# A change to a kernel

A Trainium2 kernel in raw Bass. Each change is traced through the code before it is run; then its result is given, and at the end why.

## The inputs

From the reference program:

~~~python
D_MODEL = 1024
BATCH = 1
SEQ = 1024
DEPTH = 1
N_MIXERS = 4
GROUP_W = D_MODEL // N_MIXERS
D_MIX = N_MIXERS * GROUP_W
NORM_EPS = 1e-6
POOL_WINDOWS = (2, 4, 8, 16)
POOL_CG = GROUP_W // 4
HEAD_DIM = 64
ATT_HEADS = GROUP_W // HEAD_DIM
ATT_KV_HEADS = 2
ATT_WINDOW = 128
ATT_BLOCK = 128
CONV_W = 3
RWKV_HEAD = 64
RWKV_HEADS = GROUP_W // RWKV_HEAD
LORA_W = 32
LORA_A = 32
LORA_V = 32
LORA_G = 64
RWKV_GN_EPS = 64e-5
N_A = GROUP_W
N_B = (ATT_HEADS + 2 * ATT_KV_HEADS) * HEAD_DIM
N_C = 3 * GROUP_W
N_D = 3 * GROUP_W + LORA_W + LORA_A + LORA_G
N_IN = N_A + N_B + N_C + N_D
N_GROUPS = 4
EXP_PER_GROUP = 8
N_EXPERTS = N_GROUPS * EXP_PER_GROUP
TOP_K_IN_GROUP = 2
D_EXPERT = 128
kernel_name = 'hybrid_parallel_heads_hmoe'
~~~

The reference program's inputs, by name, type and shape:

~~~text
x: float32 [1, 1024, 1024]
c: float32 [1, 1024]
w_ada: float32 [1, 1024, 6144]
b_ada: float32 [1, 6144]
norm1_g: float32 [1, 1024]
norm2_g: float32 [1, 1024]
w_in: float32 [1, 1024, 2432]
w_out: float32 [1, 1024, 1024]
pool_w: float32 [1, 4, 64, 64]
pool_scale: float32 [1, 256]
attn_sinks: float32 [1, 4]
conv_w: float32 [1, 3, 256]
rwkv_mu: float32 [1, 896]
rwkv_w0: float32 [1, 256]
rwkv_w2: float32 [1, 32, 256]
rwkv_a0: float32 [1, 256]
rwkv_a2: float32 [1, 32, 256]
rwkv_g2: float32 [1, 64, 256]
rwkv_k_k: float32 [1, 256]
rwkv_k_a: float32 [1, 256]
rwkv_r_k: float32 [1, 256]
rwkv_ln_g: float32 [1, 256]
rwkv_ln_b: float32 [1, 256]
rwkv_v0: float32 [0, 256]
rwkv_v1: float32 [0, 256, 32]
rwkv_v2: float32 [0, 32, 256]
moe_w_grp: float32 [1, 1024, 4]
moe_b_grp: float32 [1, 4]
moe_w_exp: float32 [1, 1024, 32]
moe_b_exp: float32 [1, 32]
moe_w_gate: float32 [1, 32, 1024, 128]
moe_w_up: float32 [1, 32, 1024, 128]
moe_w_down: float32 [1, 32, 128, 1024]
final_g: float32 [1024]
~~~

## The kernel

This version passes the check below. Parts that the changes do not touch are left out, as marked.

~~~python
from contextlib import ExitStack
import numpy as np
import concourse.bass as bass
from concourse import mybir
F32 = mybir.dt.float32
I32 = mybir.dt.int32
U32 = mybir.dt.uint32
ALU = mybir.AluOpType
ACT = mybir.ActivationFunctionType
AX = mybir.AxisListType
ds = bass.ds
P = 128
D = 1024
T = 1024
KD = D // P
NT = T // P
HD = 64
CH = 64
PAD = 16
TW = T + PAD
EPS = 1e-6
GN_EPS = 64e-5
E = 32
GROUPS = 4
EPG = E // GROUPS
FE = 128
CAP = P
OVT = (2 * T - 1) // CAP
TILES = E + OVT
OOB = 1 << 20
NEG = -1e30
B_R, B_K, B_V, B_LORA, B_POOL, B_Q, B_KEY, B_VAL, B_BG, B_CG, B_XI = 0, 2, 4, 6, 7, 9, 11, 12, 13, 15, 17
NB = 19
ORDER = [B_Q, B_Q + 1, B_KEY, B_VAL, B_POOL, B_POOL + 1, *range(B_BG, NB), *range(B_R, B_POOL)]
N_ATT, N_POOL, N_CONV = 4, 6, 12
MIXED = range(N_CONV, NB)
SLOT0 = 5
COL_POOL, COL_ATT, COL_CONV, COL_RWKV = 0, 256, 768, 1536
ZB = 7
# ... lines 40 to 42 left out
TURNS = NT // 2
def front_norm(m):
    return (1, 2, 4, 6)[m]
def tail_norm(m):
    return (3, 5, 7, 8)[m]
class Chain:
    def __init__(self, eng, sem):
        self.eng, self.sem, self.base, self.n, self.loop = eng, sem, 0, 0, None
    def at(self):
        return self.base + self.n if self.loop is None else self.loop[0] * self.loop[1] + (self.base + self.n)
    def note(self, ins):
        ins.then_inc(self.sem, 1)
        self.n += 1
    def wait(self):
        self.eng.wait_ge(self.sem, self.at())
    def step(self, ins):
        self.note(ins)
        self.wait()
    def enter(self, reg, per):
        self.base, self.n, self.loop = self.base + self.n, 0, (reg, per)
    def leave(self, turns):
        per = self.loop[1]
        assert self.n == per, (self.n, per)
        self.base, self.n, self.loop = self.base + per * turns, 0, None
def build(nc, w, out):
    ctx = ExitStack()
    with ctx:
        def sb(name, shape, dt=F32):
            return ctx.enter_context(nc.sbuf_tensor(name, shape, dt))
        def sem(name):
            return ctx.enter_context(nc.semaphore(name))
        PS = [ctx.enter_context(nc.psum_tensor(f"bank{i}", [P, 512], F32)) for i in range(8)]
        xn2_d = nc.dram_tensor("xn2_d", [T, D], F32, kind="Internal")
        y_d = nc.dram_tensor("y_d", [2 * T, D], F32, kind="Internal")
        REG_P = sb("REG_P", [P, NB * TW])
        REG_W = sb("REG_W", [P, 15360])
        REG_Y = sb("REG_Y", [P, 8192])
        def area(reg, at, *shape):
            n = int(np.prod(shape))
            v = reg[:, at:at + n]
            names = "abcd"[:len(shape)]
            if len(shape) > 1:
                v = v.rearrange(f"p ({' '.join(names)}) -> p {' '.join(names)}", **dict(zip(names, shape)))
            return v, at + n
        pT = REG_P[:, :].rearrange("p (b t) -> p b t", b=NB)
        hT, o = area(REG_W, 0, KD, T)
        A_ATT = o
        xin, o = area(REG_W, o, 2, D)
        xn, o = area(REG_W, o, 2, D)
        A_WIN = 15360 - 2 * KD * P
# ... lines 93 to 118 left out
        KR, o = area(REG_W, o, 2, 2, W2)
# ... lines 120 to 128 left out
        HB = (2, 4)
        bt, o = area(REG_P, TW * 7, 2, 4 * HD)
        kt, o = area(REG_P, o, 2, 4 * HD)
        vt_, o = area(REG_P, o, 2, 4 * HD)
        wk, o = area(REG_P, o, 8, 2, HD)
        uz, o = area(REG_P, o, 8, 2, HD)
        ab, o = area(REG_P, o, 8, 2, HD)
        ak, o = area(REG_P, o, 8, 2, HD)
# ... lines 137 to 144 left out
        def wo_at(k, h):
            return wo_a[:, k, h * 512:(h + 1) * 512] if k < KD - 2 else wo_b[:, k - (KD - 2), h * 512:(h + 1) * 512]
        def zt(b0, b1, m):
            return pT[:, b0:b1, PAD + m * W2:PAD + (m + 1) * W2]
# ... lines 149 to 228 left out
        S = sb("S", [P, 5, 2, HD])
        G = sb("G", [P, 2, 2, 2, HD])
# ... lines 231 to 238 left out
        def eid_view(i):
            return eidt[0:1, ds(i, 1)]
        def mskb():
            return msk[:, :, :].rearrange("p a t -> p (a t)").unsqueeze(1).to_broadcast([P, 4, 2 * CH])
        def identb(n):
            return identq[:, :].unsqueeze(1).to_broadcast([P, n, CH])
# ... lines 245 to 281 left out
            def row(n, r, k):
                return sp.dma_start(prow[r:r + k, :], v[n])
            sp.dma_start(cc[:, :], v["c"].rearrange("b (p k) -> (b p) k", k=KD)).then_inc(s["ld_c"], 16)
            def load_ada(b):
                sp.dma_start(ada[:, b], ada_v[:, :, b * 512:(b + 1) * 512]).then_inc(s_ada[b], 16)
            def load_x(j):
                sp.dma_start(xin[:, j % 2], xd[j * P:(j + 1) * P, :]).then_inc(s_x[j % 2], 16)
# ... lines 289 to 349 left out
            def load_expert(u, e):
                for dst, src in ((wg, wg_v), (wu, wu_v), (wd, wd_v)):
                    view = src[:, e] if isinstance(e, int) else src[:, ds(e, 1)]
                    d_ = dst[:, u] if isinstance(e, int) else dst[:, u:u + 1]
                    sp.dma_start(d_, view).then_inc(s_w[u], 16)
# ... lines 355 to 376 left out
            def load_outputs(j):
                for n in range(2):
                    sp.dma_start(yab[:, j % 4, n], y_d[n * T + j * P:n * T + (j + 1) * P, :]).then_inc(s_w[j % 4], 16)
# ... lines 380 to 389 left out
        def _(gp):
            ch = Chain(gp, s["chain_pool"])
            def keep(o_, in_, pattern, base, cm, op=ALU.is_ge, fill=0.0):
                ch.step(gp.affine_select(out=o_, in_=in_, compare_op=op, fill=fill, base=base, pattern=pattern,
                                         channel_multiplier=cm))
            ch.note(gp.memset(ident[:, :], 0.0))
# ... lines 396 to 412 left out
            for c in range(2):
                rr = slice(CH * c, CH * c + CH)
                ch.step(gp.tensor_copy(msk[rr, :, :], mskf[rr, :, rr]))
                ch.step(gp.tensor_copy(lmask[rr, :, :], lmf[rr, :, rr]))
# ... lines 417 to 424 left out
            ch.step(gp.memset(rmask[:, :], 1.0))
            ch.step(gp.memset(rmask[:, 0:512:CH], 0.0))
            ch.step(gp.iota(cnti[:, :], pattern=[[1, PAD]], base=1, channel_multiplier=0))
            for c in range(2):
# ... lines 429 to 434 left out
            gp.memset(tbl[:, :, :], OOB).then_inc(s["sel_ready"], 1)
            def power(out_, in_, n, ready, done, count):
                gp.wait_ge(s[ready], count)
                gp.tensor_tensor(out_, in_, mhalf[:, 0:n], ALU.pow).then_inc(s[done], 1)
            for j in range(NT):
                power(rs[:, j % 2:j % 2 + 1], ss[:, j % 2:j % 2 + 1], 1, "ms_ready", "rstd_ready", j + 1)
# ... lines 441 to 448 left out
            for c in range(2):
                u = pT[:, B_POOL + c]
                src, dst, steps = u, pm1, 2 + 2 * c
                for n in range(steps):
                    sh = 1 << n
                    ch.step(gp.tensor_tensor(dst[:, PAD:], src[:, PAD:], src[:, PAD - sh:TW - sh], ALU.add))
                    if n >= steps - 2:
                        h = n - (steps - 2)
                        r = slice(64 * h, 64 * h + 64)
                        wdt = float(2 * sh)
                        ch.note(gp.tensor_scalar(pmd[r, c, PAD:], dst[r, 2 * PAD:], 1.0 / wdt, None, ALU.mult))
# ... lines 460 to 475 left out
            def norm_power(k):
                power(nrp[:, :], nrm[:, :], 8, "w_nrm", "w_nrp", k)
            def turn(m):
                for l in range(1, 6):
                    if l == 1:
                        gp.wait_ge(s["w_ab"], 2 * m + 2)
                    elif l >= 3:
                        gp.wait_ge(s["w_t1p"], 10 * m + 2 * (l - 2))
                    gp.tensor_tensor(bl[:, l % 2], ab[:, :, 0, :], lmask[:, l:l + 1, :].to_broadcast([P, 8, CH]), ALU.mult)\
                        .then_inc(s["w_bl"], 1)
                    if l == 2 and m > 0:
                        norm_power(tail_norm(m - 1))
                if m + 1 < TURNS:
                    norm_power(front_norm(m + 1))
# ... lines 490 to 500 left out
            def tview(e, c):
                if isinstance(e, int):
                    return tbl[:, e, c:c + 1]
                return tbl[:, ds(e, 1), c:c + 1].rearrange("p o f -> p (o f)")
            last_row, last_out = gp.to_reg(T - 1), gp.to_reg(2 * T - 1)
            def pause():
                ch.note(gp.tensor_tensor(junk[:, :], mhalf[:, 0:1], mhalf[:, 0:1], ALU.mult))
            def gather(e, par):
                row_ = e if isinstance(e, int) else gp.snap(e)
                if not isinstance(e, int) or e >= 2:
                    gp.wait_ge(s["m_tx"], e - 1)
                ch.step(gp.tensor_copy(idx[:, par:par + 1], tview(row_, 1)))
                pause()
                gp.indirect_dma_start(out=xg[:, par], out_offset=None, in_=xn2_d[:, :],
                                      in_offset=bass.IndirectOffsetOnAxis(ap=idx[:, par:par + 1], axis=0),
                                      bounds_check=last_row, oob_is_err=False).then_inc(s_gx[par], 16)
            def scatter(e, par):
                row_ = e if isinstance(e, int) else gp.snap(e)
                gp.wait_ge(s["m_ya"], e + 1)
                gp.wait_ge(s["m_yd"], e + 1)
                ch.step(gp.tensor_copy(idx[:, 2 + par:3 + par], tview(row_, 0)))
                pause()
                gp.indirect_dma_start(out=y_d[:, :], out_offset=bass.IndirectOffsetOnAxis(ap=idx[:, 2 + par:3 + par], axis=0),
                                      in_=yo[:, par], in_offset=None, bounds_check=last_out,
                                      oob_is_err=False).then_inc(s_sc[par], 16)
            gather(0, 0)
            gather(1, 1)
# ... lines 528 to 535 left out
            def gather_overflow(tile):
                row_ = tile if isinstance(tile, int) else gp.snap(tile)
                ch.step(gp.tensor_copy(idx[:, 0:1], tview(row_, 1)))
                pause()
                gp.indirect_dma_start(out=xg[:, 0], out_offset=None, in_=xn2_d[:, :],
                                      in_offset=bass.IndirectOffsetOnAxis(ap=idx[:, 0:1], axis=0),
                                      bounds_check=last_row, oob_is_err=False).then_inc(s["ov_g"], 16)
            for e in (28, 29):
                scatter(e, e % 2)
# ... lines 545 to 553 left out
            with gp.Fori(0, n_ov) as i:
# ... lines 555 to 560 left out
                gp.indirect_dma_start(out=y_d[:, :], out_offset=bass.IndirectOffsetOnAxis(ap=idx[:, 2:3], axis=0),
                                      in_=yo[:, 0], in_offset=None, bounds_check=last_out,
                                      oob_is_err=False).then_inc(s["ov_sc"], 16)
                gp.wait_ge(s["ov_sc"], i * 16 + 16)
                gather_overflow(i + (E + 1))
                gp.sem_inc(s["ov_go"], 1)
            gp.sem_inc(s["f_go"], 1)
            def add_outputs(j):
                gp.wait_ge(s_w[j % 4], 48 * (E // 4) + 32 * (j // 4 + 1))
                gp.tensor_tensor(yab[:, j % 4, 0], yab[:, j % 4, 0], yab[:, j % 4, 1], ALU.add).then_inc(s["f_a"], 1)
# ... lines 571 to 577 left out
        def _(pe):
            def mm(o_, l, r, start=True, stop=True):
                return pe.matmul(o_, l, r, start=start, stop=stop, skip_group_check=True)
            def columns(out_, sums, n):
                for q in range(n):
                    last = mm(out_[:, q:q + 1], sums[:, q * P:(q + 1) * P], ones[:, 0:1])
                return last
# ... lines 585 to 602 left out
            pe.wait_ge(s["mod1_ready"], 1)
            def project(par, loads, done, mid=None):
                pe.wait_ge(s_win[par], loads)
                if done is not None:
                    pe.wait_ge(s["proj_act"], done)
                    pe.wait_ge(s["proj_dve"], done)
                for k in range(KD):
                    if k == KD // 2 and mid is not None:
                        mid()
                    for h in range(2):
                        last = mm(PS[2 * par + h][:, :], win[:, par, k, :], hT[:, k, h * 512:(h + 1) * 512], k == 0, k == KD - 1)
                last.then_inc(s["proj_ps"], 1)
            def scores(nb):
                first = isinstance(nb, int) and nb == 0
                k0 = 1 if first else 0
                ks = slice(nb * P + (PAD - P * (1 - k0)), nb * P + PAD + P) if isinstance(nb, int) else \
                    ds(nb * P + (PAD - P), 2 * P)
                pe.wait_ge(s["att_q"], nb + 1)
# ... lines 621 to 631 left out
            def flip_probs(nb, par, nxt=True):
                k0 = 1 if isinstance(nb, int) and nb == 0 else 0
                pe.wait_ge(s["att_pn"], nb + 1)
                if nxt:
                    pe.wait_ge(s["att_nm"], nb + 2)
                for h in range(4):
                    for kb in range(k0, 2):
                        last = pe.transpose(PS[4 + h // 2][:, ((h % 2) * 2 + kb) * P:((h % 2) * 2 + kb + 1) * P],
                                            sc[:, par, h, kb * P:(kb + 1) * P], ident[:, :])
                last.then_inc(s["att_tp"], 1)
            def outputs(nb, par):
                k0 = 1 if isinstance(nb, int) and nb == 0 else 0
                pe.wait_ge(s["att_v"], nb + 1)
                pe.wait_ge(s["att_tpa"], nb + 1)
                pe.wait_ge(s["att_tpd"], nb + 1)
                if isinstance(nb, int) and nb == NT - 1:
                    pe.wait_ge(s["att_y"], nb)
                for h in range(4):
# ... lines 650 to 654 left out
            def sums(nb, gates):
                pe.wait_ge(s["acb_ready"], nb * 2 + 2)
                pe.wait_ge(s["att_v"], nb + 1)
                if gates:
                    last = mm(PS[6][:, :], ones[:, :], acb.rearrange("p a b -> p (a b)"))
                else:
                    last = columns(PS[6][:, 0:4], acb.rearrange("p a b -> p (a b)"), 4)
                last.then_inc(s["mod2_ps"], 1)
# ... lines 663 to 668 left out
            def beside(g, u, gates):
                outputs(g * 2 + u, u)
                scores(g * 2 + (2 + u))
                project((1 + u) % 2, g * 32 + 32 * (4 + u), g * 2 + (6 + u),
                        lambda: (flip_probs(g * 2 + (1 + u), (1 + u) % 2), sums(g * 2 + (2 + u), gates)))
            with pe.Fori(0, 2) as g:
                for u in range(2):
                    beside(g, u, False)
            for u in range(2):
                beside(2, u, True)
            outputs(6, 0)
            project(1, 32 * 7, 12, lambda: flip_probs(7, 1, False))
            outputs(7, 1)
            project(0, 32 * 8, 13)
# ... lines 683 to 696 left out
            pe.wait_ge(s["pool_y"], 4)
            def hb(h):
                return slice(64 * (h % 2), 64 * (h % 2) + 64)
            def cr(c):
                return slice(64 * c, 64 * c + 64)
            def lora_w(m):
                pe.wait_ge(s["w_tanh"], m + 1)
                if m > 0:
                    pe.wait_ge(s["w_w1"], m)
                for p in range(2):
                    last = mm(PS[6][:, p * W2:(p + 1) * W2], lor[0:32, p * P:(p + 1) * P], lt[0:32, :])
                last.then_inc(s["w_lora"], 1)
            def lora_a(m):
                if m > 0:
                    pe.wait_ge(s["w_bon"], m)
                for p in range(2):
                    last = mm(PS[7][:, p * W2:(p + 1) * W2], lor[32:64, p * P:(p + 1) * P],
                              pT[32:64, B_LORA, PAD + m * W2:PAD + (m + 1) * W2])
                last.then_inc(s["w_lora"], 1)
            def lora_g(m):
                pe.wait_ge(s["w_sg"], m + 1)
                pe.wait_ge(s["w_tha"], m + 1)
                for p in range(2):
                    last = mm(PS[7][:, p * W2:(p + 1) * W2], lor[64:128, p * P:(p + 1) * P], lt[64:128, :])
                last.then_inc(s["w_lora"], 1)
            def norm_sums(k, squares):
                pe.wait_ge(s["w_sq"], k)
                if k > 1:
                    pe.wait_ge(s["w_nrT"], k - 1)
                for n in range(2):
                    for p in range(2):
                        c = n * 4 + p * 2
                        last = mm(PS[4][:, c:c + 2], squares[:, p, n * P:(n + 1) * P], bones[:, 0:P:64])
                last.then_inc(s["w_ss"], 1)
            def norm_flip(k):
                pe.wait_ge(s["w_nrp"], k)
                pe.transpose(PS[4][0:8, P:2 * P], nrp[:, :], ident[:, :]).then_inc(s["w_nrt"], 1)
            def norm_back(k, mean=0):
                pe.wait_ge(s["w_nrT"], k)
                if k > 1:
                    pe.wait_ge(s["w_nbu"], k - 1)
                if mean:
                    pe.wait_ge(s["w_yc"], mean)
                for p in range(2):
                    for n in range(2):
                        last = mm(PS[5][:, p * W2 + n * P:p * W2 + (n + 1) * P], sel[:, n * 2 + p, :], nrT[:, :])
                last.then_inc(s["w_nrb"], 1)
            def mean_sums(m):
                pe.wait_ge(s["w_y"], 2 * m + 2)
                if m + 1 < TURNS:
                    pe.wait_ge(s["w_nbu"], front_norm(m + 1))
                mm(PS[5][:, :], bones[:, :], yb.rearrange("p a t -> p (a t)")).then_inc(s["w_mean"], 1)
            def flip_in(bank, src, count):
                for n in range(2):
                    for p in range(2):
                        last = pe.transpose(PS[bank][:, (2 * n + p) * P:(2 * n + p + 1) * P], src(p, slice(n * P, (n + 1) * P)),
                                            ident[:, :])
                last.then_inc(s["w_tok"], 1)
            def pairs(left, m, done):
                for q in range(2):
                    for n in range(2):
                        for hh in range(2):
                            for c in range(2):
                                h, tk = 2 * hh + q, slice(n * P + CH * c, n * P + CH * c + CH)
                                at = (n * 2 + hh) * P
                                last = mm(PS[q][cr(c), at:at + P].rearrange("p (a t) -> p a t", a=2),
                                          left[hb(h), hh, tk], KR[hb(h), hh, :, tk])
                    last.then_inc(s[done], 1)
            def blocks(bank, n, left, right, done, wide=HD):
                for h in range(4):
                    for c in range(2):
                        last = mm(PS[bank][cr(c), h * wide:(h + 1) * wide], left[cr(c), n * 4 + h, :], right(n * 4 + h, cr(c)))
                last.then_inc(s[done], 1)
            def turn(m):
                def wait(name, per, k):
                    pe.wait_ge(s[name], m * per + k)
                more, tail = m + 1 < TURNS, m > 0
                wait("w_ops", 1, 1)
                if tail:
                    pe.wait_ge(s["w_y"], 2 * m)
                pairs(Bt, m, "w_abp")
                pe.wait_ge(s["w_S"], 4 * m) if tail else None
                flip_in(2, lambda p, tk: Bt[:, p, tk], 0)
                flip_in(3, lambda p, tk: Kt[:, p, tk], 0)
                if tail:
                    mean_sums(m - 1)
                wait("w_ab", 2, 2)
                pairs(Kt, m, "w_akp")
                wait("w_tka", 4, 1)
                flip_in(2, lambda p, tk: pT[:, B_V + p, PAD + m * W2 + tk.start:PAD + m * W2 + tk.stop], 0)
                wait("w_tka", 4, 2)
                flip_in(3, lambda p, tk: KR[:, p, 0, tk], 0)
                wait("w_gg", 1, 1)
                for p in range(2):
                    last = mm(PS[7][:, p * W2:(p + 1) * W2], brk[:, p, :], rk[:, p, :])
                last.then_inc(s["w_bonp"], 1)
                wait("w_x1", 1, 1)
                wait("w_tka", 4, 4)
                for n in range(2):
                    blocks(2 + n, n, xT, lambda i, r: identq[r, :], "w_xp")
                wait("w_ak", 2, 2)
                for n in range(2):
                    for h in range(4):
                        for c in range(2):
                            i = n * 4 + h
                            last = mm(PS[6][cr(c), i * HD:(i + 1) * HD], ak[cr(c), i, 0, :],
                                      vt_[cr(c), n, h * HD:(h + 1) * HD])
                last.then_inc(s["w_w1p"], 1)
                if tail:
                    norm_sums(tail_norm(m - 1), sqt)
                for l in range(1, 6):
                    for n in range(2):
                        wait("w_xa", 10, 2 * (l - 1) + n + 1)
                        wait("w_bl", 5, l)
                        blocks(n, n, bl[:, l % 2], lambda i, r: xx[r, i, :], "w_t1p")
                    if more and l == 2:
                        lora_w(m + 1)
                    if tail and l == 3:
                        norm_flip(tail_norm(m - 1))
                    if more and l == 3:
                        lora_a(m + 1)
                    if tail and l == 4:
                        norm_back(tail_norm(m - 1), m)
                    if more and l == 4:
                        norm_sums(front_norm(m + 1), sq)
                        lora_g(m + 1)
                    for n in range(2):
                        wait("w_t1", 10, 2 * (l - 1) + n + 1)
                        if l > 1:
                            wait("w_xta", 10, 2 * (l - 2) + n + 1)
                        if l < 5:
                            blocks(n, n, xT, lambda i, r: t1[r, i, :], "w_x2p")
                        blocks(2 + n, n, t1, lambda i, r: xT[r, i, :], "w_x2t")
                wait("w_w1", 1, 1)
                for n in range(2):
                    wait("w_xta", 10, 8 + n + 1)
                    blocks(n, n, xT, lambda i, r: wk[r, i].rearrange("p a d -> p (a d)"), "w_uzp", P)
                wait("w_uz", 2, 2)
                for c in range(2):
                    for n in range(2):
                        for h in range(4):
                            i, at = n * 4 + h, (n * 2 + h // 2) * HD
                            mm(PS[2 + c][hb(h), at:at + HD], uz[cr(c), i, 1, :], ab[cr(c), i, 1, :])
                            last = mm(PS[2 + c][hb(h), 256 + at:256 + at + HD], uz[cr(c), i, 1, :],
                                      bt[cr(c), n, h * HD:(h + 1) * HD])
                    last.then_inc(s["w_rgp"], 1)
                for c in range(2):
                    for n in range(2):
                        for h in range(4):
                            i, at = n * 4 + h, (n * 2 + h // 2) * HD
                            o_ = PS[c][hb(h), at:at + HD]
                            mm(o_, uz[cr(c), i, 0, :], ab[cr(c), i, 1, :], n == 0 and h < 2, False)
                            last = mm(o_, vt_[cr(c), n, h * HD:(h + 1) * HD], ak[cr(c), i, 1, :], False, False)
                    last.then_inc(s["w_pre"], 1)
                if more:
                    norm_flip(front_norm(m + 1))
                for c in range(2):
                    wait("w_G", 2, c + 1)
                    wait("w_re", 2, c + 1)
                    for n in range(2):
                        for h in range(4):
                            i, at = n * 4 + h, (n * 2 + h // 2) * HD
                            o_ = PS[2 + c][hb(h), at:at + HD]
                            mm(o_, bt[cr(c), n, h * HD:(h + 1) * HD], uz[cr(c), i, 0, :], n == 0 and h < 2, False)
                            last = mm(o_, kt[cr(c), n, h * HD:(h + 1) * HD], vt_[cr(c), n, h * HD:(h + 1) * HD], False, False)
                    last.then_inc(s["w_pre"], 1)
                if more:
                    norm_back(front_norm(m + 1))
                wait("w_pre", 4, 4)
                for n in range(2):
                    for c in range(2):
                        i = 4 * m + 2 * n + c
                        if i > 0:
                            pe.wait_ge(s["w_S"], i)
                        for h in range(4):
                            at = (n * 2 + h // 2) * HD
                            last = mm(PS[2 + c][hb(h), at:at + HD], G[hb(h), n, c, h // 2, :], S[hb(h), i % 5, h // 2, :], False, True)
                        last.then_inc(s["w_hp"], 1)
                        for h in range(4):
                            at = (n * 2 + h // 2) * HD
                            last = mm(PS[c][hb(h), at:at + HD], S[hb(h), i % 5, h // 2, :], re_[hb(h), n, h // 2, c, :], False, True)
                        if n == 1:
                            last.then_inc(s["w_yp"], 1)
            lora_w(0)
            lora_a(0)
            norm_sums(front_norm(0), sq)
            lora_g(0)
            norm_flip(front_norm(0))
            norm_back(front_norm(0))
            for m in range(TURNS):
                turn(m)
            mean_sums(TURNS - 1)
            norm_sums(tail_norm(TURNS - 1), sqt)
            norm_flip(tail_norm(TURNS - 1))
            norm_back(tail_norm(TURNS - 1), TURNS)
            pe.wait_ge(s["w_yT"], TURNS)
            pe.wait_ge(s["wo_ld"], 32)
            pe.wait_ge(s["ld_wr"], 16 * 4)
            def out_main(j):
                if j >= 2:
                    pe.wait_ge(s["op_x1"], j - 1)
                for k in range(KD):
                    for h in range(2):
                        last = mm(PS[2 * (j % 2) + h][:, :], yT[:, k, j * P:(j + 1) * P], wo_at(k, h),
                                  k == 0, k == KD - 1)
                last.then_inc(s["op_ps"], 1)
# ... lines 903 to 930 left out
            def ex_t(e, par, pre="m_", gsem=None, gcount=None, wait_free=True):
                pe.wait_ge(gsem, gcount)
                if wait_free:
                    pe.wait_ge(s[pre + "xa"], e)
                    pe.wait_ge(s[pre + "xd"], e)
                for k in range(KD):
                    last = pe.transpose(PS[k // 4][:, (k % 4) * P:(k % 4 + 1) * P], xg[:, par, k * P:(k + 1) * P], ident[:, :])
                last.then_inc(s[pre + "tx"], 1)
            def ex_gu(e, par, u, pre="m_", wsem=None, wcount=None, wait_free=True):
                pe.wait_ge(s[pre + "xa"], e + 1)
                pe.wait_ge(s[pre + "xd"], e + 1)
                pe.wait_ge(wsem, wcount)
                if wait_free:
                    pe.wait_ge(s[pre + "act"], e - 1)
                for i, wt in enumerate((wg, wu)):
                    for k in range(KD):
                        last = mm(PS[2 + par][:, i * P:(i + 1) * P], wt[:, u, k, :], xt[:, par, k, :], k == 0, k == KD - 1)
                last.then_inc(s[pre + "gu"], 1)
            def ex_dn(e, par, u, pre="m_", wait_free=True):
                pe.wait_ge(s[pre + "act"], e + 1)
                if wait_free:
                    pe.wait_ge(s[pre + "ya"], e - 1)
                    pe.wait_ge(s[pre + "yd"], e - 1)
                for h in range(2):
                    last = mm(PS[4 + 2 * par + h][:, :], ac[:, par, :], wd[:, u, h * 512:(h + 1) * 512])
                last.then_inc(s[pre + "dn"], 1)
            ex_t(0, 0, gsem=s_gx[0], gcount=16, wait_free=False)
            ex_t(1, 1, gsem=s_gx[1], gcount=16)
            ex_gu(0, 0, 0, wsem=s_w[0], wcount=48, wait_free=False)
            def turn(e, u1, gcount_, wcount_, first):
                ex_t(e + 1, (u1 + 1) % 2, gsem=s_gx[(u1 + 1) % 2], gcount=gcount_)
                ex_gu(e, u1 % 2, u1 % 4, wsem=s_w[u1 % 4], wcount=wcount_, wait_free=not first)
                ex_dn(e - 1, (u1 - 1) % 2, (u1 - 1) % 4, wait_free=not first)
            turn(1, 1, 32, 48, True)
            ex_t(3, 1, gsem=s_gx[1], gcount=32)
            ex_gu(2, 0, 2, wsem=s_w[2], wcount=48)
            ex_dn(1, 1, 1, wait_free=False)
            with pe.Fori(0, 7) as g:
                for u in range(4):
                    turn(g * 4 + (3 + u), 3 + u, g * 32 + 16 * ((4 + u) // 2 + 1), g * 48 + 48 * ((3 + u) // 4 + 1), False)
            ex_gu(31, 1, 3, wsem=s_w[3], wcount=48 * 8)
            ex_dn(30, 0, 2)
# ... lines 973 to 976 left out
            with pe.Fori(0, n_ov) as i:
                ex_t(i + E, 0, "m_", s["ov_g"], i * 16 + 16, False)
                ex_gu(i + E, 0, 0, "m_", s["ov_w"], i * 48 + 48, False)
                ex_dn(i + E, 0, 0, "m_", False)
        @block.scalar
        def _(act):
            def fn(o_, i_, f=ACT.Copy, **kw):
                return act.activation(o_, i_, f, **kw)
            act.wait_ge(s["ld_c"], 16)
            fn(ct[:, :], cc[:, :], ACT.Tanh, scale=0.5).then_inc(s["silu_t"], 1)
            def square(j):
                act.wait_ge(s_x[j % 2], 16 * (j // 2 + 1))
                fn(xn[:, j % 2], xin[:, j % 2], ACT.Square, accum_out=ss[:, j % 2:j % 2 + 1]).then_inc(s["ss_ready"], 1)
# ... lines 990 to 1000 left out
            def projected(i, par, blk=None):
                act.wait_ge(s["proj_ps"], i + 1)
                dst = pT[:, ORDER[i], PAD:PAD + 512] if blk is None else \
                    pT[:, ds(blk, 1), PAD:PAD + 512].rearrange("p o t -> p (o t)")
                if blk is None and i in MIXED:
                    b = ORDER[i]
                    fn(dst, PS[2 * par][:, :], scale=om[:, b:b + 1]).then_inc(s["proj_act"], 1)
                else:
                    fn(dst, PS[2 * par][:, :]).then_inc(s["proj_act"], 1)
            def queries(nb):
                first = isinstance(nb, int) and nb == 0
                k0 = 1 if first else 0
                tok = slice(nb * P + PAD, nb * P + PAD + P) if isinstance(nb, int) else ds(nb * P + PAD, P)
                at = slice(nb * P + PAD - P * (1 - k0), nb * P + PAD + P) if isinstance(nb, int) else ds(nb * P + (PAD - P), 2 * P)
                if not first:
                    act.wait_ge(s["att_qk"], nb)
                    act.wait_ge(s["att_vps"], nb)
                for kv in range(2):
                    r = slice(64 * kv, 64 * kv + 64)
                    fn(qz[r, 2 * kv:2 * kv + 2, :], pT[r, B_Q:B_Q + 2, tok], scale=float(HD) ** -0.5)
                fn(vs[:, k0 * P:], pT[:, B_VAL, at]).then_inc(s["att_q"], 1)
            def values(nb, par):
                k0 = 1 if isinstance(nb, int) and nb == 0 else 0
                act.wait_ge(s["att_vps"], nb + 1)
                fn(vt[:, par, k0:, :], PS[6][:, k0 * P:256].rearrange("p (a b) -> p a b", b=P)).then_inc(s["att_v"], 1)
            def exps(nb, par):
                k0 = 1 if isinstance(nb, int) and nb == 0 else 0
                act.wait_ge(s["att_nm"], nb + 1)
                for h in range(4):
                    fn(sc[:, par, h, k0 * P:], sc[:, par, h, k0 * P:], ACT.Exp, bias=nm[:, h:h + 1], accum_out=sm[:, h:h + 1])
                fn(es[:, :], es[:, :], ACT.Exp).then_inc(s["att_p"], 1)
            def flipped(nb):
                k0 = 1 if isinstance(nb, int) and nb == 0 else 0
                act.wait_ge(s["att_tp"], nb + 1)
                fn(ptT[:, 0:2, k0:, :], PS[4][:, :].rearrange("p (h a b) -> p h a b", h=2, b=P)[:, :, k0:, :])\
                    .then_inc(s["att_tpa"], 1)
# ... lines 1037 to 1081 left out
            def rates(m):
                for i, (dst, done) in enumerate(((lw, "w_th"), (aa, "w_tha"))):
                    act.wait_ge(s["w_lora"], 3 * m + i + 1)
                    for p in range(2):
                        last = fn(dst[:, p], PS[6 + i][:, p * W2:(p + 1) * W2], ACT.Tanh, scale=0.5,
                                  bias=hp[:, 2 * i + p:2 * i + p + 1])
                    last.then_inc(s[done], 1)
            def out_gate(m):
                act.wait_ge(s["w_lora"], 3 * m + 3)
                fn(gg[:, m % 3].rearrange("p a t -> p (a t)"), PS[7][:, :]).then_inc(s["w_gg"], 1)
            def decays(m):
                act.wait_ge(s["w_L"], m + 1)
                fn(Pc, Lc, ACT.Exp)
                fn(Pm, Lm, ACT.Exp)
                fn(iP, Lc, ACT.Exp, scale=-1.0).then_inc(s["w_exp"], 1)
            def squares(m):
                act.wait_ge(s["w_yc"], m + 1)
                fn(sqt, yb, ACT.Square).then_inc(s["w_sq"], 1)
            def turn(m):
                def wait(name, per, k):
                    act.wait_ge(s[name], m * per + k)
                more, tail = m + 1 < TURNS, m > 0
                for i, (dst, bank) in enumerate(((bt, 2), (kt, 3), (vt_, 2))):
                    wait("w_tok", 4, i + 1)
                    fn(dst.rearrange("p n d -> p (n d)"), PS[bank][:, :]).then_inc(s["w_tka"], 1)
# ... lines 1107 to 1115 left out
                for l in range(1, 6):
                    for n in range(2):
# ... lines 1118 to 1122 left out
                        fn(xT[:, 4 * n:4 * n + 4, :], PS[2 + n][:, 0:256].rearrange("p (h t) -> p h t", h=4))\
                            .then_inc(s["w_xta"], 1)
                    if more and l == 1:
                        squash(m + 1)
                    if more and l == 3:
                        rates(m + 1)
                    if more and l == 4:
                        out_gate(m + 1)
                for n in range(2):
                    wait("w_uzp", 2, n + 1)
                    fn(uz[:, 4 * n:4 * n + 4].rearrange("p h a d -> p (h a d)"), PS[n][:, :], scale=-1.0).then_inc(s["w_uz"], 1)
                if more:
                    decays(m + 1)
# ... lines 1136 to 1152 left out
            squares(TURNS - 1)
            def modulated(dst, j, count, tr, done, bank=4):
                act.wait_ge(s[tr], count)
                for k in range(4):
                    last = fn(dst[:, k, :], PS[bank][:, k * P:(k + 1) * P], ACT.Identity, scale=s2[:, k:k + 1],
                              bias=mod[:, M_SH2 + k:M_SH2 + k + 1])
                last.then_inc(s[done], 1)
            for j in range(NT):
                act.wait_ge(s["op_x1"], j + 1)
# ... lines 1162 to 1169 left out
            def gate(e):
                if isinstance(e, int):
                    return tbl[:, e, 2:3].bitcast(F32)
                return tbl[:, ds(e, 1), 2:3].rearrange("p o f -> p (o f)").bitcast(F32)
            def hidden(e, par, pre="m_", free=True):
                act.wait_ge(s[pre + "gu"], e + 1)
                if free:
                    act.wait_ge(s[pre + "act"], e - 1)
                fn(th[:, par, :], PS[2 + par][:, 0:P], ACT.Tanh, scale=0.5).then_inc(s[pre + "th"], 1)
            def result(e, par, pre="m_", free=None):
                act.wait_ge(s[pre + "dn"], e + 1)
                if free is not None:
                    act.wait_ge(s_sc[par], free)
                fn(yo[:, par, 0:512], PS[4 + 2 * par][:, :], scale=gate(e)).then_inc(s[pre + "ya"], 1)
            act.wait_ge(s["op_ps"], NT)
            modulated(xt[:, 0], 0, 1, "m_tx", "m_xa", 0)
            modulated(xt[:, 1], 1, 2, "m_tx", "m_xa", 0)
            hidden(0, 0, free=False)
            modulated(xt[:, 0], 2, 3, "m_tx", "m_xa", 0)
            hidden(1, 1, free=False)
            result(0, 0)
            modulated(xt[:, 1], 3, 4, "m_tx", "m_xa", 0)
# ... lines 1192 to 1203 left out
            with act.Fori(0, n_ov) as i:
                modulated(xt[:, 0], 0, i + (E + 1), "m_tx", "m_xa", 0)
                hidden(i + E, 0, free=False)
                result(i + E, 0)
            for j in range(NT):
# ... lines 1209 to 1213 left out
        def _(dve):
            ch = Chain(dve, s["chain_dve"])
            tt, ts, stt = dve.tensor_tensor, dve.tensor_scalar, dve.scalar_tensor_tensor
            def flat3(ap):
                return ap.rearrange("p a t -> p (a t)")
# ... lines 1219 to 1222 left out
            def mean_square(j, phase):
                dve.wait_ge(s["ss_ready"], phase * NT + j + 1)
                ts(ss[:, j % 2:j % 2 + 1], ss[:, j % 2:j % 2 + 1], 1.0 / D, EPS, ALU.mult, ALU.add).then_inc(s["ms_ready"], 1)
            def normed(j):
                mean_square(j, 0)
                dve.wait_ge(s["rstd_ready"], j + 1)
                dve.wait_ge(s_x[j % 2], 16 * (j // 2 + 1))
                ts(xn[:, j % 2], xin[:, j % 2], rs[:, j % 2:j % 2 + 1], None, ALU.mult).then_inc(s["xn_ready"], 1)
            def summed(dst, src, done):
                ch.step(ts(dst, src[:, 0], cc[:, 0:1], None, ALU.mult))
                for k in range(1, KD):
                    last = stt(dst, src[:, k], cc[:, k:k + 1], dst, ALU.mult, ALU.add)
                    if k < KD - 1:
                        ch.step(last)
                last.then_inc(s[done], 1)
            dve.wait_ge(s["silu_ready"], 1)
            for b in range(4):
# ... lines 1240 to 1280 left out
            def attended(nb):
                dve.wait_ge(s["att_o"], nb + 1)
                tok = slice(nb * P, nb * P + P) if isinstance(nb, int) else ds(nb * P, P)
                dve.tensor_copy(yT[:, 2:4, tok], PS[7][:, 0:2 * P].rearrange("p (a t) -> p a t", a=2)).then_inc(s["att_y"], 1)
            def softmax(nb, par):
# ... lines 1286 to 1302 left out
            def flipped(nb):
                k0 = 1 if isinstance(nb, int) and nb == 0 else 0
                dve.wait_ge(s["att_tp"], nb + 1)
                dve.tensor_copy(ptT[:, 2:4, k0:, :], PS[5][:, :].rearrange("p (h a b) -> p h a b", h=2, b=P)[:, :, k0:, :])\
                    .then_inc(s["att_tpd"], 1)
# ... lines 1308 to 1317 left out
            def half_blocks(n, loads):
                if not isinstance(n, int) or n >= 1:
                    dve.wait_ge(s["mod2_ps"], n)
                for par in range(2):
                    dve.wait_ge(s_ada[par], loads)
                    summed(acb[:, par], adb[:, par], "acb_ready")
            def gate_columns(n):
                dve.wait_ge(s["mod2_ps"], n + 1)
                dst = gtb[:, n // 6, (n % 2) * 512:(n % 2 + 1) * 512]
                tt(dst, dst, PS[6][:, :], ALU.add).then_inc(s["mod2_ready"], 1)
            def mod_columns(n):
                dve.wait_ge(s["mod2_ps"], n + 1)
                tt(mod[:, ds(n * 4 + 16, 4)], PS[6][:, 0:4], pc[:, ds(n * 4 + 16, 4)], ALU.add).then_inc(s["mod2_ready"], 1)
# ... lines 1331 to 1370 left out
            def keys_scaled(m):
                for p in range(2):
                    ch.note(ts(kkr[:, p], pT[:, B_K + p, PAD + m * W2:PAD + (m + 1) * W2], pc[:, R_KK + p:R_KK + p + 1], None,
                               ALU.mult))
            def sigmoid(m):
                dve.wait_ge(s["w_tanh"], m + 1)
                ts(lt[64:128, :], lt[64:128, :], 0.5, 0.5, ALU.mult, ALU.add).then_inc(s["w_sg"], 1)
            def norm_scale(k, a, b, op0, op1):
                dve.wait_ge(s["w_ss"], k)
                ts(nrm[:, :], PS[4][:, 0:8], a, b, op0, op1).then_inc(s["w_nrm"], 1)
            def key_norm(m):
                norm_scale(front_norm(m), 1e-24, None, ALU.max, ALU.bypass)
            def norm_turned(k):
                dve.wait_ge(s["w_nrt"], k)
                dve.tensor_copy(nrT[:, :], PS[4][0:8, P:2 * P]).then_inc(s["w_nrT"], 1)
            def log_decays(m):
                dve.wait_ge(s["w_th"], m + 1)
                c = -0.5 * float(np.exp(-0.5))
                ch.step(ts(lw, lw, 1.0, c, ALU.add, ALU.mult))
                ch.step(dve.tensor_tensor_scan(flat3(Lc), rmask[:, :], flat3(lw), 0.0, ALU.mult, ALU.add))
                tt(Lm, Lc, lw, ALU.subtract).then_inc(s["w_L"], 1)
            def keys(m):
                dve.wait_ge(s["w_tha"], m + 1)
                for p in range(2):
                    ch.note(ts(Kt[:, p], aa[:, p], hp[:, 4 + p:5 + p], hp[:, 6 + p:7 + p], ALU.mult, ALU.add))
                ch.wait()
                ch.note(tt(zt(B_K, B_K + 2, m), zt(B_K, B_K + 2, m), Kt, ALU.mult))
                ch.step(ts(aa, aa, 0.5, 0.5, ALU.mult, ALU.add))
            def normed_keys(m):
                k = front_norm(m)
                dve.wait_ge(s["w_nrb"], k)
                tt(flat3(kkr), flat3(kkr), PS[5][:, :], ALU.mult).then_inc(s["w_nbu"], 1)
            def operands(m):
                dve.wait_ge(s["w_nbu"], front_norm(m))
                dve.wait_ge(s["w_exp"], m + 1)
                zr, zk = zt(B_R, B_R + 2, m), zt(B_K, B_K + 2, m)
                ch.step(tt(aa, kkr, aa, ALU.mult))
                ch.note(tt(Bt, aa, iP, ALU.mult))
                ch.note(tt(KR[:, :, 0, :], kkr, Pm, ALU.mult))
                ch.note(tt(KR[:, :, 1, :], zr, Pc, ALU.mult))
                ch.note(tt(Kt, zk, iP, ALU.mult))
                ch.note(tt(rk, zr, zk, ALU.mult))
                ch.wait()
                dve.tensor_copy(pend[:, m % 2], Pc[:, :, CH - 1::CH]).then_inc(s["w_ops"], 1)
            def centred(m):
                dve.wait_ge(s["w_mean"], m + 1)
                stt(flat3(yb), PS[5][:, :], -1.0 / HD, flat3(yb), ALU.mult, ALU.add).then_inc(s["w_yc"], 1)
            def finished(m):
                k = tail_norm(m)
                dve.wait_ge(s["w_nrb"], k)
                tt(flat3(yb), flat3(yb), PS[5][:, :], ALU.mult).then_inc(s["w_nbu"], 1)
                dve.wait_ge(s["w_nbu"], k)
                for p in range(2):
                    ch.note(ts(yb[:, p], yb[:, p], pc[:, R_LNG + p:R_LNG + p + 1], pc[:, R_LNB + p:R_LNB + p + 1], ALU.mult, ALU.add))
                ch.wait()
                ch.step(tt(yb, yb, bon[:, m % 2], ALU.add))
                tt(yT[:, 6:8, m * W2:(m + 1) * W2], yb, gg[:, m % 3], ALU.mult).then_inc(s["w_yT"], 1)
            def turn(m):
                def wait(name, per, k):
                    dve.wait_ge(s[name], m * per + k)
                def masked(dst, q):
                    return tt(dst[:, q::2].rearrange("p i a t -> p i (a t)"), PS[q][:, :].rearrange("p (i x) -> p i x", i=4),
                              mskb(), ALU.mult)
                more, tail = m + 1 < TURNS, m > 0
                for q in range(2):
                    wait("w_abp", 2, q + 1)
                    masked(ab, q).then_inc(s["w_ab"], 1)
                wait("w_ab", 2, 2)
                ch.step(tt(t1, ab[:, :, 0, :], lmask[:, 0:1, :].to_broadcast([P, 8, CH]), ALU.mult))
                tt(xT, identb(8), t1, ALU.subtract).then_inc(s["w_x1"], 1)
                for q in range(2):
                    wait("w_akp", 2, q + 1)
                    masked(ak, q).then_inc(s["w_ak"], 1)
                if tail:
                    centred(m - 1)
# ... lines 1446 to 1467 left out
                for c in range(2):
                    wait("w_rgp", 2, c + 1)
                    tt(G[:, :, c].rearrange("p n q d -> p n q d"), PS[2 + c][:, 256:512].rearrange("p (n q d) -> p n q d", n=2, q=2),
                       identq[:, :].unsqueeze(1).unsqueeze(1).to_broadcast([P, 2, 2, CH]), ALU.add).then_inc(s["w_G"], 1)
                    tt(re_[:, :, :, c, :], PS[2 + c][:, 0:256].rearrange("p (n q t) -> p n q t", n=2, q=2),
                       KR.rearrange("p q a (n c t) -> p a n q c t", n=2, c=2)[:, 1, :, :, c, :], ALU.add).then_inc(s["w_re"], 1)
                if more:
                    norm_turned(front_norm(m + 1))
# ... lines 1476 to 1495 left out
            dve.wait_ge(s["xr_ld"], 16 * NT)
            def modulated(dst, count, tr, done, bank=5):
                dve.wait_ge(s[tr], count)
                for k in range(4, KD):
                    last = ts(dst[:, k, :], PS[bank][:, (k - 4) * P:(k - 3) * P], s2[:, k:k + 1],
                              mod[:, M_SH2 + k:M_SH2 + k + 1], ALU.mult, ALU.add)
                last.then_inc(s[done], 1)
            for j in range(NT):
                dve.wait_ge(s["op_ps"], j + 1)
# ... lines 1505 to 1519 left out
            def b3(ap, n):
                return ap.unsqueeze(2).to_broadcast([P, NT, n])
            def row3(ap, n):
                return ap.unsqueeze(1).to_broadcast([P, NT, n])
            L = lg[:, :, 0:GROUPS]
            X = lg[:, :, GROUPS:]
            def pick(vals, n, top, where, hot):
                ch.step(dve.tensor_reduce(top, vals, AX.X, ALU.max))
                key = rt["ky"][:, :, 0:n]
                ch.step(tt(key, vals, b3(top, n), ALU.is_ge))
                ch.step(ts(key, key, -64.0, 64.0, ALU.mult, ALU.add))
                ch.step(tt(key, key, row3(rt["i32"][:, 0:n], n), ALU.add))
                ch.step(dve.tensor_reduce(where, key, AX.X, ALU.min))
                ch.step(tt(hot, row3(rt["i32"][:, 0:n], n), b3(where, n), ALU.is_equal))
# ... lines 1534 to 1574 left out
            def step(f):
                for n, side in enumerate(sides):
                    ch.note(f(n, *side))
                ch.wait()
# ... lines 1579 to 1613 left out
            def gate(e):
                if isinstance(e, int):
                    return tbl[:, e, 2:3].bitcast(F32)
                return tbl[:, ds(e, 1), 2:3].rearrange("p o f -> p (o f)").bitcast(F32)
            def hidden(e, par, pre="m_", free=True):
                dve.wait_ge(s[pre + "th"], e + 1)
                ch.step(stt(a1[:, par, :], th[:, par, :], 1.0, PS[2 + par][:, 0:P], ALU.add, ALU.mult))
                if free:
                    dve.wait_ge(s[pre + "dn"], e - 1)
                stt(ac[:, par, :], a1[:, par, :], 0.5, PS[2 + par][:, P:2 * P], ALU.mult, ALU.mult).then_inc(s[pre + "act"], 1)
            def result(e, par, pre="m_", free=None):
                dve.wait_ge(s[pre + "dn"], e + 1)
                if free is not None:
                    dve.wait_ge(s_sc[par], free)
                ts(yo[:, par, 512:], PS[5 + 2 * par][:, :], gate(e), None, ALU.mult).then_inc(s[pre + "yd"], 1)
# ... lines 1629 to 1655 left out
            def sums(j):
                a_ = yab[:, j % 4, 0]
                dve.wait_ge(s["f_a"], j + 1)
                tt(a_, a_, gtb[:, 1], ALU.mult).then_inc(s["f_c"], 1)
                dve.wait_ge(s["f_c"], j + 1)
                tt(x1[:, j], x1[:, j], a_, ALU.add).then_inc(s["f_x2"], 1)
# ... lines 1662 to 1669 left out
_INS = ["x", "c", "w_ada", "b_ada", "norm1_g", "norm2_g", "w_in", "w_out", "pool_w", "pool_scale", "attn_sinks", "conv_w",
        "rwkv_mu", "rwkv_w0", "rwkv_w2", "rwkv_a0", "rwkv_a2", "rwkv_g2", "rwkv_k_k", "rwkv_k_a", "rwkv_r_k", "rwkv_ln_g",
        "rwkv_ln_b", "moe_w_grp", "moe_b_grp", "moe_w_exp", "moe_b_exp", "moe_w_gate", "moe_w_up", "moe_w_down", "final_g"]
def kernel(**inputs):
# ... lines 1674 to 1679 left out
    for name in _INS:
        a = _np.ascontiguousarray(inputs[name])
        arrays[f"in_{name}"] = a
        args[name] = nc.dram_tensor(f"in_{name}", a.shape, _mybir.dt.from_np(a.dtype), kind="ExternalInput").ap()
    out = nc.dram_tensor("out_dram", (1, T, D), F32, kind="ExternalOutput").ap()
# ... lines 1685 to 1688 left out
~~~

## The check

Each version is built for the chip and then run in the instruction-level simulator with its race detector on. The run must end, and the outputs must be finite and agree with the reference within bounds. A version can fail by a data race, a semaphore race, a deadlock, NaN or inf, wrong values, a read of memory that it has not written, or a refusal by the build. The simulator fills memory that was never written with NaN and refuses most reads of bytes that still belong to an earlier tile.

## Change 1, to the kernel above

~~~diff
--- before.py
+++ after.py
@@ -753,15 +753,15 @@
                                             ident[:, :])
                 last.then_inc(s["w_tok"], 1)
             def pairs(left, m, done):
-                for q in range(2):
-                    for n in range(2):
-                        for hh in range(2):
-                            for c in range(2):
-                                h, tk = 2 * hh + q, slice(n * P + CH * c, n * P + CH * c + CH)
-                                at = (n * 2 + hh) * P
-                                last = mm(PS[q][cr(c), at:at + P].rearrange("p (a t) -> p a t", a=2),
-                                          left[hb(h), hh, tk], KR[hb(h), hh, :, tk])
-                    last.then_inc(s[done], 1)
+                for n in range(2):
+                    for hh in range(2):
+                        at = (n * 2 + hh) * P
+                        for c, q in ((0, 0), (1, 1), (1, 0), (0, 1)):
+                            h, tk = 2 * hh + q, slice(n * P + CH * c, n * P + CH * c + CH)
+                            last = mm(PS[q][cr(c), at:at + P].rearrange("p (a t) -> p a t", a=2),
+                                      left[hb(h), hh, tk], KR[hb(h), hh, :, tk])
+                            if n == 1 and hh == 1 and (c, q) in ((1, 0), (0, 1)):
+                                last.then_inc(s[done], 1)
             def blocks(bank, n, left, right, done, wide=HD):
                 for h in range(4):
                     for c in range(2):
@@ -832,22 +832,30 @@
                     wait("w_xta", 10, 8 + n + 1)
                     blocks(n, n, xT, lambda i, r: wk[r, i].rearrange("p a d -> p (a d)"), "w_uzp", P)
                 wait("w_uz", 2, 2)
-                for c in range(2):
-                    for n in range(2):
-                        for h in range(4):
-                            i, at = n * 4 + h, (n * 2 + h // 2) * HD
-                            mm(PS[2 + c][hb(h), at:at + HD], uz[cr(c), i, 1, :], ab[cr(c), i, 1, :])
+                quads = ((0, 0), (1, 1), (0, 1), (1, 0))
+                for n in range(2):
+                    for hh in range(2):
+                        at = (n * 2 + hh) * HD
+                        for c, q in quads:
+                            h, i = 2 * hh + q, n * 4 + 2 * hh + q
                             last = mm(PS[2 + c][hb(h), 256 + at:256 + at + HD], uz[cr(c), i, 1, :],
                                       bt[cr(c), n, h * HD:(h + 1) * HD])
-                    last.then_inc(s["w_rgp"], 1)
-                for c in range(2):
-                    for n in range(2):
-                        for h in range(4):
-                            i, at = n * 4 + h, (n * 2 + h // 2) * HD
-                            o_ = PS[c][hb(h), at:at + HD]
-                            mm(o_, uz[cr(c), i, 0, :], ab[cr(c), i, 1, :], n == 0 and h < 2, False)
-                            last = mm(o_, vt_[cr(c), n, h * HD:(h + 1) * HD], ak[cr(c), i, 1, :], False, False)
-                    last.then_inc(s["w_pre"], 1)
+                        for c, q in quads:
+                            h, i = 2 * hh + q, n * 4 + 2 * hh + q
+                            last = mm(PS[2 + c][hb(h), at:at + HD], uz[cr(c), i, 1, :], ab[cr(c), i, 1, :])
+                            if n == 1 and hh == 1 and (c, q) in quads[2:]:
+                                last.then_inc(s["w_rgp"], 1)
+                for n in range(2):
+                    for hh in range(2):
+                        at = (n * 2 + hh) * HD
+                        for c, q in quads:
+                            h, i = 2 * hh + q, n * 4 + 2 * hh + q
+                            mm(PS[c][hb(h), at:at + HD], uz[cr(c), i, 0, :], ab[cr(c), i, 1, :], n == 0 and hh == 0, False)
+                        for c, q in quads:
+                            h, i = 2 * hh + q, n * 4 + 2 * hh + q
+                            last = mm(PS[c][hb(h), at:at + HD], vt_[cr(c), n, h * HD:(h + 1) * HD], ak[cr(c), i, 1, :], False, False)
+                            if n == 1 and hh == 1 and (c, q) in quads[2:]:
+                                last.then_inc(s["w_pre"], 1)
                 if more:
                     norm_flip(front_norm(m + 1))
                 for c in range(2):
~~~

### Trace

**Step 1. Hunks.**
- Hunk 1, `pairs`: loop order becomes n, hh, then (c, q) in (0,0), (1,1), (1,0), (0,1). It touches PS[0], PS[1], `left` (Bt or Kt), KR, and `w_abp` or `w_akp`.
- Hunk 2a, the `w_rgp` block: order n, hh, with the G half (columns 256 and up) over `quads`, then the re half over `quads`. It touches PS[2], PS[3], uz, bt, ab and `w_rgp`.
- Hunk 2b, the first `w_pre` block: four uz·ab products, then four vt_·ak products per (n, hh). It touches PS[0], PS[1], the start flags and `w_pre`.

**Step 2. Coverage and indices in `pairs`.** `h = 2 * hh + q` gives h%2 = q, so `hb(h)` is still partitions 64q to 64q+63. `at = (n * 2 + hh) * P` takes 0, 128, 256, 384. The (c, q) tuple lists all four pairs once, for 16 matmuls as before. First trip (n=0, hh=0): (0,0) writes PS[0] partitions 0–63, columns 0–127, from tokens 0–63. (1,1) writes PS[1] partitions 64–127 from tokens 64–127. Last trip (n=1, hh=1): `at` is 384 and (0,1) reads tokens 128–191 of head 3. Operands match the old ones for each output.

**Step 3. Do the two increments still mean what the reader takes them for?** The reader is `wait("w_abp", 2, q + 1)` followed by `masked(ab, q)`, which reads all of PS[q]. In the last trip, (1,0) carries the first increment. By then PS[0] has had (0,0) and (1,0) of every (n, hh). The second increment is on (0,1), when PS[1] has (1,1) and (0,1). The Trainium skill, on the tensor engine, states that matmuls start and complete in program order, so an increment on the last one covers the earlier ones. Value 2m+1 means PS[0] is done and 2m+2 means PS[1] is done. The count is two per call, so totals stay 2 per turn for `w_abp` and `w_akp`.

**Step 4. Does the vector engine read a bank under write?** After 2m+1 it reads PS[0], while the only remaining matmul, (0,1), writes PS[1]. The interleave now writes PS[1] earlier than before. Before the first call stand `wait("w_ops", 1, 1)` and, for m>0, `pe.wait_ge(s["w_y"], 2 * m)`. Before the second, `wait("w_ab", 2, 2)` covers both masked reads. These waits stand before the whole loop and none stood between the old q halves, so PS[1] is as free at the new early write as at the old one. This closes for both banks.

**Step 5. Do different row tiles now meet in one bank?** The contraction partitions are 64q and the output bank is q, so row tile 0 writes only PS[0] and row tile 1 only PS[1]. Adjacent (0,0) and (1,1) may overlap in the array, but in different banks. (1,1) and (1,0) share the output column half, yet again in different banks. The PSUM hazard between row tiles is not reached. Each matmul has start=True and no partner to add, so clearing another region's bits loses no data.

**Step 6. The `w_rgp` block.** i = 4n + 2hh + q equals n*4+h, and `at = (n * 2 + hh) * HD` equals the old `(n * 2 + h // 2) * HD`. G columns are 256+at, up to 511; re columns go up to 255. The output is PS[2+c], partitions 64q, and the contraction rows are `cr(c)`: row tile c goes only to bank 2+c. The pairings (0,0), (1,1) and (0,1), (1,0) therefore change bank each time.
`quads[2:]` is ((0,1), (1,0)). At n=1, hh=1, all four G products precede the re products. The first increment is after (0,1), when PS[2] has both halves complete. The second, after (1,0), completes PS[3]. The vector side's `wait("w_rgp", 2, c + 1)` then reads PS[2+c] only. The one PE write left after the first increment is to PS[3].

**Step 7. Is PS[3] free at its new earlier write?** `wait("w_xta", 10, 8 + n + 1)` for n=0 and 1 has required 10m+10, the tenth evacuation, so the scalar reads of both PS[2] and PS[3] are finished. `wait("w_uz", 2, 2)` also stands ahead. uz and ab are produced before these waits. bt was copied before the third `w_tok` copy, and `wait("w_tka", 4, 4)` passed earlier. No new source is read early.

**Step 8. Accumulation bits in the `w_pre` block.** The old start was `n == 0 and h < 2`, which is n=0, hh=0, q=0 or 1; the new one is `n == 0 and hh == 0`. The question is whether one start can wipe a partial sum opened before it. The four starts are bank 0 low half, bank 1 high half, bank 0 high half and bank 1 low half. The Trainium skill, on PSUM, gives a start's zero region as the bank times the written quadrants, and each half is two whole quadrants. The four regions are disjoint. vt_·ak with start=False then adds at columns 0–63 onto set bits. At hh=1, columns 64–127 have clear bits, so uz·ab overwrites and vt_·ak adds. Middle trip n=1, hh=0 at columns 128–191 behaves likewise, and the last, n=1, hh=1, at 192–255. Summation order per element is uz·ab, then vt_·ak, as before, so the values do not move.

**Step 9. Are PS[0] and PS[1] free, and are the counts kept?** `wait("w_uz", 2, 2)` follows the scalar reads of both banks. vt_ was ready for `w_w1p`; ak is covered by `wait("w_ak", 2, 2)`. The increments are on (0,1) and (1,0) of the last trip: two here plus two in the later, unchanged loop make four, matching `wait("w_pre", 4, 4)`. Row tile c again writes only bank c. While the vector engine reads PS[2] or PS[3] for G and re, this block writes PS[0] and PS[1], so no bank is shared.

**Step 10. Names and reuse.** `quads` is local to `turn` and defined before use. The removed `o_` is assigned again in each later loop that uses it; later `c`, `n`, `h`, `i` and `at` are assigned anew. The later bank 2+c accumulation keeps its `w_G` and `w_re` waits and its own start flags, so bits left by the reordered block do not matter there. For overwrites of Bt, KR or uz, the final increment is still the last matmul of its block, and fewer reads remain after the first increment than before. Scalar and vector lines of `turn` are partly left out; the printed waits keep their counts and meanings.

**Step 11. Weighing.** No fault emerges. The riskiest point is the read of PS[0] or PS[2] after the first increment, now with interleaved banks. It is closed by `(c, q) in ((1, 0), (0, 1))` and `quads[2:]`, which put the first increment after the last write of that bank. The start flags are closed by `n == 0 and hh == 0` on disjoint zero regions. The forecast is that this version passes.

Verdict before the run: it passes the check (chance of passing: 95 in 100).

### Result

The version passed the check. It also gave the right result on a Trainium2 chip.

## Why change 1 passed

A near version failed with a data race:

~~~text
PsumBankConflict: PSUM bank conflict (core 0): DVE READ(bank2) and the earlier PE WRITE(bank2) both use PSUM bank 2, partitions 64-95, and nothing orders them: the earlier instruction is PE instruction #959 and engine DVE is only synchronized with PE instructions through #958.
Prior Instruction I-2025 :  PE Matmult out=[dt.float32@bank2_set+32960:[[512, 64], [1, 64]]] in=[dt.float32@REG_P_set+11824:[[19760, 64], [1, 64]], dt.float32@REG_P_set+10800:[[19760, 64], [1, 64]]] start_tensor_calc=True stop_tensor_calc=True tile_size=(64, 64) tile_position=(0, 64)  update:S[w_rgp]++1
[cut]
~~~

From that version to this one:

~~~diff
--- before.py
+++ after.py
@@ -833,5 +833,5 @@
                     blocks(n, n, xT, lambda i, r: wk[r, i].rearrange("p a d -> p (a d)"), "w_uzp", P)
                 wait("w_uz", 2, 2)
-                quads = ((0, 0), (1, 1), (1, 0), (0, 1))
+                quads = ((0, 0), (1, 1), (0, 1), (1, 0))
                 for n in range(2):
                     for hh in range(2):
~~~

The likeliest place to break is the first of the two `w_rgp` increments. The vector engine does `wait("w_rgp", 2, c + 1)` and reads `PS[2 + c]`, so the first increment must follow the last write of PS[2]. The increments sit on `quads[2:]` at `n == 1 and hh == 1`. With `quads = ((0, 0), (1, 1), (0, 1), (1, 0))`, entry (0, 1) finishes PS[2], increments, and only (1, 0) into PS[3] remains. Matmuls complete in program order (the Trainium skill, tensor engine), so the increment covers all earlier PS[2] writes.

The near version ended in (1, 0), (0, 1). Its first increment followed the last PS[3] write and released the PS[2] reader while (0, 1) had still to write there. The message fits: bank 2, partitions 64-95, PE instruction #959 at `tile_position=(0, 64)`, contraction rows from 0 and output from 64, hence c=0, q=1, itself carrying `update:S[w_rgp]++1`; the vector engine was synchronized only through #958.

`pairs` needs the opposite order, because there the bank is `PS[q]`: (1, 0) finishes PS[0], then (0, 1) finishes PS[1]. The deciding rule, from the code and confirmed by the message, is that the k-th increment must follow the last write of the bank the k-th wait guards, unless the later writes of that bank wait for that reader.

The trace in hindsight. The forecast was right. Step 6 decided it: it followed `quads[2:]` to (0, 1), "when PS[2] has both halves complete", and noted that the one write left in the block goes to PS[3]. Step 3 did the same for `pairs`, with bank q. Steps 4 and 10 lean partly on left-out lines, such as the producer of `w_y` and the middle of the scalar and vector `turn`; the clean run leaves no doubt open there for the simulator. The correct chip result agrees with steps 5 and 6 on row tiles and step 8 on start flags.

To carry over. When matmuls of several banks are interleaved and one counting semaphore releases the banks in turn, check that each increment sits after the last write of the bank its reader takes next, unless the later writes of that bank wait for that reader. Redo this per block, since the bank index may be c in one and q in another.
